# A change to a kernel

A Trainium2 kernel in raw Bass. Each change is traced through the code before it is run; then its result is given, and at the end why.

## The inputs

From the reference program:

~~~python
D_MODEL = 1024
BATCH = 1
SEQ = 512
DEPTH = 2
CHUNK = 64
QBLOCK = 128
HEAD_DIM = 64
EPS = 1e-6
H_FOX = 8
H_CHK = 8
N_LEFT_CHUNKS = 8
BAND = (N_LEFT_CHUNKS + 1) * CHUNK
REL_CLIP = 256
N_REL = CHUNK - 1 + REL_CLIP + 1
FORGET_BIAS = 3.0
H_SB = 8
H_MLA = 8
Q_LORA = 384
KV_LORA = 256
NOPE_DIM = 64
ROPE_DIM = 32
V_DIM = 64
ROPE_THETA = 10000.0
D_FF = 4 * D_MODEL
N_EVEN = (DEPTH + 1) // 2
N_ODD = DEPTH // 2
W_FOX = H_FOX * HEAD_DIM
W_CHK = H_CHK * HEAD_DIM
W_SB = H_SB * HEAD_DIM
W_MLA = H_MLA * V_DIM
SPLIT_AB = [W_FOX, W_FOX, W_FOX, H_FOX, W_CHK, W_CHK, W_CHK]
SPLIT_CD = [W_SB, W_SB, W_SB, Q_LORA, KV_LORA, ROPE_DIM]
IN_AB = sum(SPLIT_AB)
IN_CD = sum(SPLIT_CD)
MIX_AB = W_FOX + W_CHK
MIX_CD = W_SB + W_MLA
DEPTH_2 = 1
NORM_EPS = 1e-6
NEG_INF = -1e30
FORCE_SCORE = 1e9
DIFF_HEADS = 4
DIFF_VDIM = 2 * HEAD_DIM
DIFF_Q_BLOCK = 128
NSA_HEADS = 8
NSA_KV_GROUPS = 2
NSA_HPG = NSA_HEADS // NSA_KV_GROUPS
CMP_LEN = 32
CMP_STRIDE = 16
SEL_LEN = 64
WINDOW = 512
def setup_inputs(seed=0):
    out = dict(first_inputs(seed))
    for name, value in second_inputs(seed + 1).items():
        if name != "x":
            out[name + "_2"] = value
    return out
def setup_inputs(seed=0):
    import zlib
    import numpy as np
    out = dict(_drawn_inputs(seed))
    spreads = {}
    factors = {'rel_bias': 2.786,
     'q_norm': 8.0,
     'kv_norm': 5.384,
     'attn_norm_g_2': 4.949,
     'diff_subln_g_2': 7.46,
     'cmp_pe_k_2': 8.0,
     'cmp_pe_v_2': 3.51,
     'ffn_norm_g_2': 4.114,
     'final_norm_g_2': 2.808}
    for name, (base, spread) in spreads.items():
        noise = np.random.default_rng([zlib.crc32(name.encode()), seed]).standard_normal(out[name].shape)
        drawn = base * np.exp(spread * noise) if base else spread * noise
        out[name] = jnp.asarray(drawn.astype(out[name].dtype))
    for name, factor in factors.items():
        out[name] = (out[name] * factor).astype(out[name].dtype)
    return out
~~~

## The kernel

This version passes the check below. Parts that the changes do not touch are left out, as marked.

~~~python
from contextlib import ExitStack, contextmanager
import numpy as np
import concourse.bass as bass
from concourse import mybir
F32 = mybir.dt.float32
F32R = mybir.dt.float32r
I32 = mybir.dt.int32
ALU = mybir.AluOpType
ACT = mybir.ActivationFunctionType
X = mybir.AxisListType.X
P = 128
S = 512
D = 1024
KT = D // P
NB = S // P
# ... lines 16 to 18 left out
EPS = 1e-6
NEG = -1e30
Q_TILES, KV_TILES = 3, 2
C_TILES = Q_TILES + KV_TILES
# ... lines 23 to 43 left out
    at, out = 0, {}
    for name, width in spec:
# ... lines 46 to 48 left out
PC, N_PARAM = columns(PARAM_COLS)
CO, N_CONST = columns(CONST_COLS)
class Count:
    def __init__(self):
        self.now, self.loops, self.skip = 0, [], 0
    def at(self, off=0, scale=1):
        value = self.now * scale + off
        for i, per in self.loops:
            value = i * (per * scale) + value
        return value
    def past(self, least):
        return self.now > least
# ... lines 61 to 66 stand in the diff
        counts = [Count() for name in self.NAMES]
        (self.slab, self.gemm, self.step, self.out, self.hi, self.lo, self.h32, self.acc, self.rstd,
# ... lines 69 to 85 left out
AB_ITEMS = [(name, p, 8) for p in range(8) for name in "vqk"]
AB_AHEAD, AB_STEPS, HALF, TURN_AT = 30, 32, 3, 5
TABLES = {8: 0, 11: 1, 19: 2, 23: 3}
def units(items, low, high):
    at = 0
    for name, p, n in items:
        for j in range(n):
            if low <= at < high:
                if (name == "q" and j == TURN_AT) or (name == "q1" and j == 1):
# ... lines 95 to 100 stand in the diff
CD_ITEMS = [(name, p, 8) for p in range(4) for name in "vqk"] + \
           [(name, p, n) for p in range(4, 8) for name, n in (("c0", 2), ("c1", 2), ("q0", 3), ("q1", 3))]
STICK_STEPS, CD_STEPS, CD_AHEAD = 16, 32, 30
def cd_plan():
    at, out = CD_AHEAD, {}
# ... lines 106 to 110 left out
        for side in range(2):
# ... lines 112 to 119 left out
E_BASE, DIFF_STEPS, E_STEPS, E_AHEAD = 64, 16, 48, 6
# ... lines 121 to 134 left out
        tiles = [(name, p, j, 2 * KT if name == "w1" else KT) for name, p in items
                 for j in range(2 * KT if name == "w1" else KT)]
# ... lines 137 to 143 left out
    for h, tiles in enumerate(halves):
# ... lines 145 to 147 left out
E_PLAN = plan_e()
# ... lines 149 to 152 left out
    for name, p, turn in ends_of(h):
# ... lines 154 to 162 left out
def build(nc, slabs, x_in, params_in, consts_in, pos1_in, pos2_in, rel_in, lam_in, y_out):
    n_slabs = slabs.shape[0]
    rel_rows = nc.dram_tensor("rel_rows", (8, E_LEN), F32, kind="Internal").ap()
    with ExitStack() as stack:
        def sb(name, shape, dt=F32, scope=stack):
# ... lines 168 to 176 stand in the diff
        raw = sb("raw", [2, SLAB])
# ... lines 178 to 181 left out
        region = ExitStack()
# ... lines 183 to 185 left out
        region = ExitStack()
# ... lines 187 to 191 left out
        V, VT = sb("V", [2, NB, P]), sb("VT", [S])
        probs, turned = sb("probs", [2, 2, S]), sb("turned", [2, S])
        tmp = sb("tmp", [4, S])
# ... lines 195 to 198 left out
        tops, cmp_w, sub_g = sb("tops", [NB, 2]), sb("cmp_w", [NB, 2]), sb("sub_g", [1])
        neg_lam = sb("neg_lam", [1])
        rstd, rstd_in = sb("rstd", [S]), sb("rstd_in", [S])
        gain2 = sb("gain2", [KT])
        region = ExitStack()
# ... lines 204 to 207 left out
        region = ExitStack()
# ... lines 209 to 214 left out
        region = ExitStack()
# ... lines 216 to 221 stand in the diff
        blk_hi, blk_lo = sb("blk_hi", [CMP_M, CC], F32R, region), sb("blk_lo", [CMP_M, CC], F32R, region)
# ... lines 223 to 229 left out
        region = ExitStack()
# ... lines 231 to 234 left out
        region = ExitStack()
# ... lines 236 to 239 left out
        region = ExitStack()
        sq, acc, acc2 = sb("sq", [2, S], F32, region), sb("acc", [S], F32, region), sb("acc2", [S], F32, region)
        region.close()
        region = ExitStack()
        soft = sb("soft", [2, 2, S], F32, region)
        region.close()
        region = ExitStack()
        sq_e, rs = sb("sq_e", [S], F32, region), sb("rs", [S], F32, region)
        pcT = sb("pcT", [2, S], F32, region)
# ... lines 249 to 251 left out
        ident, ones = consts[:, CO["ident"]], consts[:, CO["ones"]]
        x_landed = [sem(f"x_landed{j}") for j in range(KT)]
        small_landed, pos_landed, params_landed = sem("small_landed"), sem("pos_landed"), sem("params_landed")
        forget_split, forget_full, forget_in = sem("forget_split"), sem("forget_full"), sem("forget_in")
# ... lines 256 to 258 left out
        gemm_full, gemm_free = sem("gemm_full"), sem("gemm_free")
        act_hi, act_lo = sem("act_hi"), sem("act_lo")
# ... lines 261 to 266 left out
        angles_ready, sines_ready = sem("angles_ready"), sem("sines_ready")
        gates_soft, lam_in_ready, lam_exp = sem("gates_soft"), sem("lam_sums"), sem("lam_exp")
        h32_ready, w1_used, kr_ready = sem("h32_ready"), sem("w1_used"), sem("kr_ready")
        x2_ready, blk_ready, blk_hi_ready = sem("x2_ready"), sem("blk_ready"), sem("blk_hi_ready")
        logits_ready, pc_exp, pc_ready = sem("logits_ready"), sem("pc_exp"), sem("pc_ready")
        slab_used = sem("slab_used")
# ... lines 273 to 278 stand in the diff
        qk_hi, qk_split = sem("qk_hi"), sem("qk_split")
        norm_full, mean_ready, gate_ready = sem("norm_full"), sem("mean_ready"), sem("gate_ready")
        block = stack.enter_context(nc.Block())
# ... lines 282 to 316 left out
        def _(pe):
# ... lines 318 to 329 left out
            def gemm_slab(hi, lo, tiles=KT, width=P, fresh=0, ready=None):
# ... lines 331 to 338 left out
                last.then_inc(gemm_full, 1)
                c.slab.now += 1
                c.gemm.now += 1
                if fresh:
                    c.lo.now += tiles
# ... lines 344 to 356 stand in the diff
                if kt % 4 == 0:
                    pe.wait_ge(slab_split, c.slab.at(1 + kt // 4, 2))
                last = product(G[:, c.gemm.slot, :], kt, P, h_hi[:, kt, :], h_lo[:, kt, :], kt == 0, kt == KT - 1)
            last.then_inc(gemm_full, 1)
            c.gemm.now += 1
# ... lines 362 to 392 stand in the diff
# ... lines 393 to 421 left out
            def values(s):
# ... lines 423 to 435 stand in the diff
                            last.then_inc(valued, 1)
            def early_out(n, low, high):
                slot = (c.gemm.slot + n) % 2
# ... lines 439 to 451 left out
                if high == KT:
                    last.then_inc(gemm_full, 1)
            EARLY = {27: ((0, 0, 1), (0, 1, 2)), 28: ((0, 2, 3), (0, 3, 4)), 29: ((0, 4, 5), (0, 5, 6)),
# ... lines 455 to 460 stand in the diff
# ... lines 461 to 496 left out
            norm_sum(KT)
            for j in range(Q_TILES - 1):
                gemm_slab(h_hi, h_lo)
# ... lines 500 to 520 stand in the diff
                            last = product(bank, j, P, h_hi[:, j, :], h_lo[:, j, :], j == 0, j == n - 1)
                            c.slab.now += j == n - 1
                        else:
                            if p == 4 and j == 0:
                                pe.wait_ge(act_lo, cd_lo + C_TILES)
# ... lines 526 to 529 left out
                            kt = j + (Q_TILES if name[0] == "c" else 0)
                            last = product(bank, kt, P, cn_hi[:, kt, :], cn_lo[:, kt, :], j == 0, j == n - 1,
                                           col=tile % 8 * P)
                            if tile % 8 == 7:
                                c.slab.now += 1
                                if j < n - 1:
# ... lines 536 to 544 stand in the diff
                    pe.wait_ge(taken, AB_STEPS + s - 1)
                for head in range(2):
                    pe.matmul(SC[:, 2 * b + head, i * P:w], ident_r[:, :], strict_r[:, :], start=True, stop=False,
                              skip_group_check=True)
            def cd_scores(s):
                p, i, b, w = block_of(s)
# ... lines 551 to 557 stand in the diff
                        pe.matmul(SC[:, 2 * b + head, 0:w], q[0:96, p % 2, i * P:w], k[0:96, p % 2, 0:w], start=True,
# ... lines 559 to 578 left out
            def cd_values(s):
# ... lines 580 to 598 stand in the diff
                    if s == 26 and side == 1:
                        c.lo.now += C_TILES
# ... lines 601 to 624 left out
# ... lines 625 to 637 stand in the diff
# ... lines 638 to 648 left out
                else:
                    if j % 4 == 0:
                        pe.wait_ge(slab_split, c.slab.at(1 + j // 4, 2))
                    if name == "q" and p == 0:
                        pe.wait_ge(act_lo, c.lo.at(j + 1))
                    width = 24 if name == "ng" else P
                    last = product(bank[0:width, :], j, width, h_hi[:, j, :], h_lo[:, j, :], j == 0, j == n - 1)
# ... lines 656 to 670 stand in the diff
                elif name == "gt":
# ... lines 672 to 689 left out
                elif name == "ns":
                    pe.wait_ge(sub_sq, p + 1)
# ... lines 692 to 698 stand in the diff
                elif name == "pct":
# ... lines 700 to 709 stand in the diff
# ... lines 710 to 712 left out
            def e_scores(s):
                p, i, br, w = e_step(s)
# ... lines 715 to 736 left out
            def e_compressed(s):
# ... lines 738 to 766 stand in the diff
# ... lines 767 to 769 left out
            for s in range(E_STEPS + 1):
# ... lines 771 to 776 left out
# ... lines 777 to 782 stand in the diff
                    pe.wait_ge(act_lo, c.lo.at(KT))
# ... lines 784 to 810 left out
        def _(act):
# ... lines 812 to 825 left out
            def link(ins):
                ins.then_inc(act_step, 1)
                c.link.now += 1
                act.wait_ge(act_step, c.link.at())
# ... lines 830 to 906 left out
            def even(s, w, need):
                b = s % 2
                act.wait_ge(shared, need)
                for head in range(2):
                    act.activation(probs[:, b, head, 0:w], probs[:, b, head, 0:w], ACT.Copy,
# ... lines 912 to 918 stand in the diff
# ... lines 919 to 926 left out
            act.wait_ge(forget_in, 1)
            link(act.activation(tmp[0:8, 1, :], tmp[0:8, 2, :], ACT.Abs, bias=params[0:8, PC["b_forget"]]))
            link(act.activation(tmp[0:8, 1, :], tmp[0:8, 1, :], ACT.Exp, scale=-1.0))
            act.activation(tmp[0:8, 1, :], tmp[0:8, 1, :], ACT.Ln, bias=ones[0:8, 0:1]).then_inc(gates_soft, 1)
            products(KT, AB_AHEAD)
# ... lines 932 to 944 stand in the diff
# ... lines 945 to 998 left out
            def cd_products(low, high):
# ... lines 1000 to 1006 stand in the diff
# ... lines 1007 to 1024 left out
            def soften(s):
# ... lines 1026 to 1037 left out
                if s < STICK_STEPS:
                    act.activation(c_raw[:, 0:2, 0:w], z, ACT.Relu)
# ... lines 1040 to 1046 stand in the diff
            round_norm(cn_hi, Q_TILES)
            cd_products(8, 16)
            rsqrt(rstd_in)
# ... lines 1050 to 1055 stand in the diff
                    weigh(AB_STEPS + s, (s % 4 + 1) * P)
# ... lines 1057 to 1064 stand in the diff
            project_out(gains_of("mlp1"))
# ... lines 1066 to 1109 left out
            def e_half(h):
# ... lines 1111 to 1115 left out
                for name, p, j, n in E_PLAN.get(h, ()):
# ... lines 1117 to 1119 left out
                        c.slab.now += 1
# ... lines 1121 to 1127 stand in the diff
                if h == 11:
                    blocks_high(1)
            def e_square(p):
# ... lines 1131 to 1147 stand in the diff
                if s < DIFF_STEPS:
# ... lines 1149 to 1158 stand in the diff
            act.preload_act_table(ACT.Sigmoid)
# ... lines 1160 to 1203 left out
        def _(dve):
            c = Counts()
            def link(ins):
                ins.then_inc(dve_step, 1)
                c.link.now += 1
                dve.wait_ge(dve_step, c.link.at())
# ... lines 1210 to 1248 left out
            def norm_tiles(src, gains, hi, lo, tiles):
                g = PC[gains].start
                normed(src[:, 0, :], params[:, g:g + 1], tmp[:, 0, :], rstd_in)
                for j in range(tiles):
                    if j + 1 < tiles:
                        normed(src[:, j + 1, :], params[:, g + j + 1:g + j + 2], tmp[:, (j + 1) % 2, :], rstd_in)
                    dve.wait_ge(act_hi, c.hi.at(1))
                    dve.tensor_tensor(lo[:, j, :], tmp[:, j % 2, :], hi[:, j, :].bitcast(F32),
                                      ALU.subtract).then_inc(act_lo, 1)
                    c.lo.now += 1
                    dve.wait_ge(act_lo, c.lo.at())
                    c.hi.now += 1
# ... lines 1261 to 1267 stand in the diff
            def add_out(gains=None, beside=lambda j: None, more=False, squares=True):
# ... lines 1269 to 1322 left out
# ... lines 1323 to 1329 stand in the diff
                        k = "qk".index(name)
                        dve.wait_ge(qk_hi, 2 * p + k + 1)
# ... lines 1332 to 1345 stand in the diff
                        last = dve.tensor_tensor(VT[:, :], bank, rstd[:, :], ALU.mult)
# ... lines 1347 to 1369 left out
            def take(s):
# ... lines 1371 to 1374 left out
                dve.tensor_copy(turned[:, :, 0:w], SC[:, 2 * b:2 * b + 2, 0:w]).then_inc(taken, 1)
            def shares(s):
                b = s % 2
                dve.wait_ge(weighed, 2 * (s + 1))
# ... lines 1379 to 1385 stand in the diff
                    n = TABLES[s - 2]
                    dve.wait_ge(t_landed, 16 * (n + 1))
                    dve.tensor_tensor(table[:, n % 2, :, 0:P], table[:, n % 2, :, 0:P],
                                      consts[:, CO["chunk"]][:, ::-1].unsqueeze(1).to_broadcast([P, 2, P]),
# ... lines 1390 to 1396 stand in the diff
# ... lines 1397 to 1419 left out
# ... lines 1420 to 1425 stand in the diff
                if s >= 1:
# ... lines 1427 to 1442 stand in the diff
                c.slab.now += 1
                return s
            def split_u(j, s):
                dve.wait_ge(act_hi, c.hi.at(1))
# ... lines 1447 to 1484 left out
            def cd_low_parts(low, high):
                for name, p, j, n in units(CD_ITEMS, low, high):
                    if name in "qk" and j == n - 1:
                        k = "qk".index(name)
                        dve.wait_ge(qk_hi, 16 + 2 * p + k + 1)
# ... lines 1490 to 1503 stand in the diff
# ... lines 1504 to 1537 left out
            def cd_take(s):
# ... lines 1539 to 1542 left out
                dve.tensor_copy(turned[:, :, 0:w], SC[:, 2 * b:2 * b + 2, 0:w]).then_inc(taken, 1)
            def cd_shares(s):
                b = s % 2
                dve.wait_ge(weighed, 64 + 2 * (s - STICK_STEPS + 1))
# ... lines 1547 to 1553 stand in the diff
# ... lines 1554 to 1565 left out
# ... lines 1566 to 1575 stand in the diff
                    cd_evacuated(*cd_half(s, 0))
                if s < STICK_STEPS:
# ... lines 1578 to 1585 stand in the diff
                    shared_keys((s - 11) // 4)
# ... lines 1587 to 1598 stand in the diff
            link(dve.tensor_tensor(rstd[:, :], rstd[:, :], rstd_in[:, :], ALU.mult))
            link(dve.tensor_scalar(sub_g[:, :], params[:, PC["subln"]], 1.0 - LAM_INIT, None, ALU.mult))
            e_hi, e_lo = c.hi.now, c.lo.now
# ... lines 1602 to 1620 left out
            def e_second(name, p):
# ... lines 1622 to 1640 left out
                elif name == "cs":
# ... lines 1642 to 1648 left out
                    dve.tensor_tensor(p4, p4, cmp_w[:, :, :].unsqueeze(3).to_broadcast([P, NB, 2, 32]),
# ... lines 1650 to 1659 stand in the diff
                    dve.wait_ge(valued, e_valued(4 * (p - 1)))
                if name == "pct" and p >= 2:
                    dve.wait_ge(valued, e_valued(DIFF_STEPS + 8 * (p - 1)))
                if name in ROTATED:
                    if E_ROPE[name, p] > 1:
# ... lines 1665 to 1671 stand in the diff
                    last = dve.tensor_tensor(VT[:, :], bank, rstd[:, :], ALU.mult)
                elif name == "ng":
# ... lines 1674 to 1679 left out
                    last = dve.tensor_copy({"vt": V[:, p % 2, :, :], "vst": V_sel[:, :, :], "vwt": V_win[:, :, :]}[name],
                                           bank)
# ... lines 1682 to 1743 left out
            def e_combine(s):
                b, w = s % 2, e_step(s)[3]
                dve.wait_ge(halved, s + 1)
                dve.scalar_tensor_tensor(probs[:, b, 0, 0:w], probs[:, b, 0, 0:w], share[:, b, 0:1], probs[:, b, 1, 0:w],
# ... lines 1748 to 1754 stand in the diff
            dve.memset(V_cmp[:, :], 0.0)
            link(dve.memset(pcT[64:128, :, :], 0.0))
            for h in range(-E_AHEAD, 0):
                e_half(h)
# ... lines 1759 to 1771 stand in the diff
# ... lines 1772 to 1774 left out
                                             ALU.mult, ALU.mult)
# ... lines 1776 to 1781 stand in the diff
# ... lines 1782 to 1845 left out
    tiles = []
# ... lines 1847 to 1876 left out
    for first, tiles in ((0, 8), (8, 8), (16, 6)):
# ... lines 1878 to 1944 left out
~~~

## The check

Each version is built for the chip and then run in the instruction-level simulator with its race detector on. The run must end, and the outputs must be finite and agree with the reference within bounds. A version can fail by a data race, a semaphore race, a deadlock, NaN or inf, wrong values, a read of memory that it has not written, or a refusal by the build. The simulator fills memory that was never written with NaN and refuses most reads of bytes that still belong to an earlier tile. The race detector takes semaphore waits and drains, with what follows from them, as order. Queue order serves between TensorE's matmuls and transposes, except in the row-tile case below; on another engine it does not order a compute instruction's write after an earlier compute instruction's read, whatever the distance. It also counts as data races, when nothing orders them, two engines on one PSUM bank and 32-partition quadrant, reads included; two matmuls from different row tiles of one tiling mode into one bank and quadrant; and two Pool instructions in which different Q7 cores both read or both write the same 16 partitions, the cores being counted from each operand's start partition. A wait on an engine's compute instruction covers its earlier compute instructions. Most reads of SBUF or PSUM bytes last written under another tensor's name are refused, padding included.

## Change 1, to the kernel above

~~~diff
--- before.py
+++ after.py
@@ -61,6 +61,13 @@
     @property
     def slot(self):
         return (self.now - self.skip) % 2
+    def settle(self, slot):
+        self.skip = (self.now - slot) % 2
+def ring(begun, slot):
+    order = (2, slot, 1 - slot)
+    banks = {item: order[n % 3] for n, item in enumerate(begun)}
+    last = order[(len(begun) - 1) % 3]
+    return banks, 1 - last if last < 2 else slot
 class Counts:
     NAMES = ("slab", "gemm", "step", "out", "hi", "lo", "h32", "acc", "rstd", "rope", "ln", "link", "norm", "gate")
     def __init__(self):
@@ -95,6 +102,8 @@
                     yield "vt", p, 0, 0
                 yield name, p, j, n
             at += 1
+def begun_in(tiles):
+    return [(name, p) for name, p, j, n in tiles if j == 0]
 def half(s, side):
     low = AB_AHEAD + (2 * s + side) * HALF
     return low, low + HALF
@@ -168,9 +177,9 @@
             return scope.enter_context(nc.sbuf_tensor(name, [P] + list(shape), dt))
         def sem(name):
             return stack.enter_context(nc.semaphore(name))
-        G = stack.enter_context(nc.psum_tensor("gemm_banks", [P, 2, S], F32))
+        G = stack.enter_context(nc.psum_tensor("gemm_banks", [P, 3, S], F32))
         SC = stack.enter_context(nc.psum_tensor("score_banks", [P, 4, S], F32))
-        OB = stack.enter_context(nc.psum_tensor("out_banks", [P, 2, S], F32))
+        OB = stack.enter_context(nc.psum_tensor("out_bank", [P, S], F32))
         x = sb("x", [KT, S])
         h_hi, h_lo = sb("h_hi", [KT, S], F32R), sb("h_lo", [KT, S], F32R)
         u_hi, u_lo = sb("u_hi", [KT, S], F32R), sb("u_lo", [KT, S], F32R)
@@ -216,6 +225,7 @@
         k_sel, k_win = sb("k_sel", [S], F32, region), sb("k_win", [S], F32, region)
         V_sel, V_win = sb("V_sel", [NB, P], F32, region), sb("V_win", [NB, P], F32, region)
         kcmp, V_cmp = sb("kcmp", [CQ], F32, region), sb("V_cmp", [P], F32, region)
+        o_raw = sb("o_raw", [S], F32, region)
         gates = sb("gates", [NB, 24], F32, region)
         sc_c, pc = sb("sc_c", [NB, CQ], F32, region), sb("pc", [NB, CQ], F32, region)
         blk = sb("blk", [CMP_M, CC], F32, region)
@@ -273,6 +283,7 @@
         halved, blk_lo_ready = sem("halved"), sem("blk_lo_ready")
         hid_exp, hid_ready, gate_exp = sem("hid_exp"), sem("hid_ready"), sem("gate_exp")
         sub_sq, sub_rstd, sub_scaled = sem("sub_sq"), sem("sub_rstd"), sem("sub_scaled")
+        out_copied = sem("out_copied")
         scored, maxed, weighed = sem("scored"), sem("maxed"), sem("weighed")
         shared, evened, flipped = sem("shared"), sem("evened"), sem("flipped")
         taken, valued = sem("taken"), sem("valued")
@@ -344,13 +355,13 @@
             def norm_sum(squares, sums=None, bank=1):
                 c.acc.now += squares
                 pe.wait_ge(acc_ready, c.acc.at())
-                pe.matmul(OB[:, bank, :], ones, (acc if sums is None else sums)[:, :], start=True,
+                pe.matmul(OB[:, :] if bank else SC[:, 3, :], ones, (acc if sums is None else sums)[:, :], start=True,
                           stop=True).then_inc(norm_full, 1)
             pe.wait_ge(forget_split, 2)
             for kt in range(KT):
                 pe.wait_ge(act_lo, c.lo.at(kt + 1))
                 for n, (w, h) in enumerate(((wf_hi, h_hi), (wf_hi, h_lo), (wf_lo, h_hi))):
-                    last = pe.matmul(OB[0:8, 0, :], w[:, kt, :], h[:, kt, :], start=(kt == 0 and n == 0),
+                    last = pe.matmul(OB[0:8, :], w[:, kt, :], h[:, kt, :], start=(kt == 0 and n == 0),
                                      stop=(kt == KT - 1 and n == 2), skip_group_check=True)
                 if kt == KT - 1:
                     last.then_inc(forget_full, 1)
@@ -362,31 +373,42 @@
             c.slab.now += 1
             c.lo.now += KT
             pe.wait_ge(small_landed, 16)
-            norm_sum(KT)
+            norm_sum(KT, bank=0)
             pe.wait_ge(masks_ready, 3)
-            vt_done = {}
+            used, done = {}, {}
+            def enter_ring(begun):
+                banks, after = ring(begun, c.gemm.slot)
+                used.clear()
+                done.clear()
+                used.update({1 - c.gemm.slot: c.gemm.now - 1, c.gemm.slot: c.gemm.now - 2})
+                return banks, after
+            def open_ring(bank):
+                if used.get(bank, -1) >= 0:
+                    pe.wait_ge(gemm_free, used[bank] + 1)
+                return G[:, bank, :]
+            def close_ring(last, bank, name, p):
+                last.then_inc(gemm_full, 1)
+                used[bank] = c.gemm.now
+                c.gemm.now += 1
+                done[name, p] = c.gemm.at()
+            ab_banks, ab_after = enter_ring(begun_in(units(AB_ITEMS, KT, 8 * len(AB_ITEMS))))
+            done["v", 0] = 1
             def products(low, high):
                 for name, p, j, n in units(AB_ITEMS, low, high):
-                    bank = G[:, c.gemm.slot, :]
+                    at = ab_banks[name, p]
                     if name == "vt":
-                        pe.wait_ge(gemm_free, c.gemm.at())
-                        bank = G[:, 1 - c.gemm.slot, :]
+                        pe.wait_ge(gemm_free, done["v", p])
+                        bank = open_ring(at)
                         for t in range(NB):
                             last = pe.transpose(bank[:, t * P:(t + 1) * P], VT[:, t * P:(t + 1) * P], ident)
-                        last.then_inc(gemm_full, 1)
-                        c.gemm.now += 1
-                        c.gemm.skip += 1
-                        vt_done[p] = c.gemm.at()
+                        close_ring(last, at, name, p)
                         continue
-                    if j == 0:
-                        if c.gemm.past(1):
-                            pe.wait_ge(gemm_free, c.gemm.at(-1))
+                    bank = open_ring(at) if j == 0 else G[:, at, :]
                     if j % 4 == 0:
                         pe.wait_ge(slab_split, c.slab.at(1 + j // 4, 2))
                     last = product(bank, j, P, h_hi[:, j, :], h_lo[:, j, :], j == 0, j == n - 1)
                     if j == n - 1:
-                        last.then_inc(gemm_full, 1)
-                        c.gemm.now += 1
+                        close_ring(last, at, name, p)
                         c.slab.now += 1
             def block_of(s):
                 return s // 4, s % 4, s % 2, (s % 4 + 1) * P
@@ -423,13 +445,13 @@
                 p, i, b, w = block_of(s)
                 pe.wait_ge(taken, s + 1)
                 if i == 0:
-                    pe.wait_ge(gemm_free, vt_done[p])
-                    if p >= 2:
-                        pe.wait_ge(act_lo, c.lo.at(p - 1))
+                    pe.wait_ge(gemm_free, done["vt", p])
+                    if p >= 1:
+                        pe.wait_ge(act_lo, c.lo.at(p))
                 for j in range(i + 1):
                     for head in range(2):
                         chans = slice(HEAD * head, HEAD * (head + 1))
-                        last = pe.matmul(OB[chans, p % 2, i * P:w], V[:, p % 2, j, chans],
+                        last = pe.matmul(OB[chans, i * P:w], V[:, p % 2, j, chans],
                                          turned[:, head, j * P:(j + 1) * P], start=(j == 0), stop=(j == i),
                                          skip_group_check=True)
                         if j == i:
@@ -455,6 +477,8 @@
                      30: ((1, 0, 1), (1, 1, 2)), 31: ((1, 2, 3), (1, 3, 4)), 32: ((0, 6, 7), (1, 4, 5))}
             def beside(s, side):
                 if s in EARLY:
+                    if s == min(EARLY) and side == 0:
+                        c.gemm.settle(ab_after)
                     early_out(*EARLY[s][side])
                 else:
                     products(*half(s, side))
@@ -500,21 +524,19 @@
             gemm_slab(h_hi, h_lo, width=64)
             for j in range(KV_TILES):
                 gemm_slab(h_hi, h_lo)
-            cd_done = {}
+            cd_banks, cd_after = enter_ring(begun_in(units(CD_ITEMS, 0, 1000)))
             cd_lo = c.lo.at()
             marks["cd_lo"] = cd_lo
             def cd_products(low, high):
                 for name, p, j, n in units(CD_ITEMS, low, high):
-                    bank = G[:, c.gemm.slot, :]
+                    at = cd_banks[name, p]
                     if name == "vt":
-                        pe.wait_ge(gemm_free, c.gemm.at())
-                        bank = G[:, 1 - c.gemm.slot, :]
+                        pe.wait_ge(gemm_free, done["v" if p < 4 else "c1", p])
+                        bank = open_ring(at)
                         for t in range(NB):
                             last = pe.transpose(bank[:, t * P:(t + 1) * P], VT[:, t * P:(t + 1) * P], ident)
-                        c.gemm.skip += 1
                     else:
-                        if j == 0:
-                            pe.wait_ge(gemm_free, c.gemm.at(-1))
+                        bank = open_ring(at) if j == 0 else G[:, at, :]
                         if p < 4:
                             if j % 4 == 0:
                                 pe.wait_ge(slab_split, c.slab.at(1 + j // 4, 2))
@@ -536,9 +558,7 @@
                                     last.then_inc(slab_used, 1)
                         if j < n - 1:
                             continue
-                    last.then_inc(gemm_full, 1)
-                    c.gemm.now += 1
-                    cd_done[name, p] = c.gemm.at()
+                    close_ring(last, at, name, p)
             def cd_bias(s):
                 p, i, b, w = block_of(s)
                 if s >= 2:
@@ -551,7 +571,7 @@
                 if p >= 4:
                     pe.wait_ge(taken, AB_STEPS + s - 1)
                     if i == 0:
-                        pe.wait_ge(gemm_free, cd_done["q1", p])
+                        pe.wait_ge(gemm_free, done["q1", p])
                         pe.wait_ge(kr_ready, min(p - 3, 2))
                     for head in range(2):
                         q, k = ((QT, KTT), (QM, KM))[head]
@@ -580,19 +600,21 @@
                 p, i, b, w = block_of(s)
                 pe.wait_ge(taken, AB_STEPS + s + 1)
                 if i == 0:
-                    pe.wait_ge(gemm_free, cd_done["vt", p])
-                    if p >= 2:
-                        pe.wait_ge(act_lo, cd_lo + C_TILES + p - 1)
+                    pe.wait_ge(gemm_free, done["vt", p])
+                    if p >= 1:
+                        pe.wait_ge(act_lo, cd_lo + C_TILES + p)
                 for j in range(i + 1):
                     for head in range(2):
                         chans = slice(HEAD * head, HEAD * (head + 1))
-                        last = pe.matmul(OB[chans, p % 2, i * P:w], V[:, p % 2, j, chans],
+                        last = pe.matmul(OB[chans, i * P:w], V[:, p % 2, j, chans],
                                          turned[:, head, j * P:(j + 1) * P], start=(j == 0), stop=(j == i),
                                          skip_group_check=True)
                         if j == i:
                             last.then_inc(valued, 1)
             def cd_beside(s, side):
                 if s in EARLY:
+                    if s == min(EARLY) and side == 0:
+                        c.gemm.settle(cd_after)
                     early_out(*EARLY[s][side])
                 else:
                     cd_products(*cd_half(s, side))
@@ -625,13 +647,12 @@
             for n in range(2, KT):
                 gemm_slab(u_hi, u_lo)
             mlp()
-            e_done = {}
+            e_banks, e_after = enter_ring(begun_in(e for h in sorted(E_PLAN) for e in E_PLAN[h]))
             e_lo = c.lo.at(KT)
             marks["e_lo"] = e_lo
             def e_tile(name, p, j, n):
-                bank = G[:, c.gemm.slot, :]
-                if j == 0:
-                    pe.wait_ge(gemm_free, c.gemm.at(-1))
+                at = e_banks[name, p]
+                bank = open_ring(at) if j == 0 else G[:, at, :]
                 if name == "w1":
                     if j == 0:
                         pe.wait_ge(blk_lo_ready, p + 1)
@@ -656,15 +677,17 @@
                     if j == n - 1:
                         c.slab.now += 1
                 if j == n - 1:
-                    last.then_inc(gemm_full, 1)
-                    c.gemm.now += 1
+                    close_ring(last, at, name, p)
                     if name == "q" and p == 0:
                         c.lo.now += KT
                         norm_sum(2 * KT)
                         norm_sum(0, acc2, 0)
+            TURNED = {"vt": "v", "vst": "vs", "vwt": "vw", "gt": "ng", "tk": "w1"}
             def e_turn(name, p):
-                pe.wait_ge(gemm_free, c.gemm.at())
-                bank = G[:, 1 - c.gemm.slot, :]
+                at = e_banks[name, p]
+                if name in TURNED:
+                    pe.wait_ge(gemm_free, done[TURNED[name], p])
+                bank = open_ring(at)
                 if name in ("vt", "vst", "vwt"):
                     for t in range(NB):
                         last = pe.transpose(bank[:, t * P:(t + 1) * P], VT[:, t * P:(t + 1) * P], ident)
@@ -692,7 +715,7 @@
                     last = pe.matmul(bank, ones, sq_e[:, :], start=True, stop=True)
                 elif name == "cs":
                     pe.wait_ge(rope_ready, E_ROPE["nq", p])
-                    pe.wait_ge(gemm_free, e_done["w2", 0])
+                    pe.wait_ge(gemm_free, done["w2", 0])
                     for i in range(NB):
                         last = pe.matmul(bank[:, i * CQ:(i + 1) * CQ], QT[:, p % 2, i * P:(i + 1) * P], kcmp[:, :],
                                          start=True, stop=True)
@@ -700,10 +723,7 @@
                     pe.wait_ge(pc_ready, p + 1)
                     for i in range(NB):
                         last = pe.transpose(bank[0:CQ, i * P:(i + 1) * P], pc[:, i, :], ident)
-                last.then_inc(gemm_full, 1)
-                c.gemm.now += 1
-                c.gemm.skip += 1
-                e_done[name, p] = c.gemm.at()
+                close_ring(last, at, name, p)
             def e_half(h):
                 for name, p, j, n in E_PLAN.get(h, ()):
                     if n == 1:
@@ -738,29 +758,34 @@
                 p, i, br, w = e_step(s)
                 if br == 1:
                     if i == 0:
-                        pe.wait_ge(gemm_free, max(e_done["pct", p], e_done["w2", 1]))
-                        pe.wait_ge(act_lo, e_lo + p + 3)
-                    pe.matmul(OB[:, p % 2, i * P:w], V_cmp[:, :], pcT[:, p % 2, i * P:w], start=True, stop=False,
+                        pe.wait_ge(gemm_free, max(done["pct", p], done["w2", 1]))
+                        if p == 0:
+                            pe.wait_ge(out_copied, 4)
+                            pe.wait_ge(sub_sq, 4)
+                        else:
+                            pe.wait_ge(act_lo, e_lo + 4 + p)
+                    pe.matmul(OB[:, i * P:w], V_cmp[:, :], pcT[:, p % 2, i * P:w], start=True, stop=False,
                               skip_group_check=True)
             def e_values(s):
                 p, i, br, w = e_step(s)
                 pe.wait_ge(taken, E_BASE + s + 1)
                 if br == 0:
                     if i == 0:
-                        pe.wait_ge(gemm_free, e_done["vt", p])
-                        if p >= 2:
-                            pe.wait_ge(act_lo, e_lo + p - 1)
+                        pe.wait_ge(gemm_free, done["vt", p])
+                        if p >= 1:
+                            pe.wait_ge(out_copied, p)
+                            pe.wait_ge(sub_sq, p)
                     for j in range(i + 1):
-                        last = pe.matmul(OB[:, p % 2, i * P:w], V[:, p % 2, j, :], turned[:, 0, j * P:(j + 1) * P],
+                        last = pe.matmul(OB[:, i * P:w], V[:, p % 2, j, :], turned[:, 0, j * P:(j + 1) * P],
                                          start=(j == 0), stop=(j == i), skip_group_check=True)
                     last.then_inc(valued, 1)
                     return
                 if p == 0 and i == 0:
-                    pe.wait_ge(gemm_free, e_done[("vst", "vwt")[br - 1], 0])
+                    pe.wait_ge(gemm_free, done[("vst", "vwt")[br - 1], 0])
                 for j in range(i + 1):
                     for head in range(2):
                         chans = slice(HEAD * head, HEAD * (head + 1))
-                        last = pe.matmul(OB[chans, p % 2, i * P:w], (V_sel, V_win)[br - 1][:, j, chans],
+                        last = pe.matmul(OB[chans, i * P:w], (V_sel, V_win)[br - 1][:, j, chans],
                                          turned[:, head, j * P:(j + 1) * P], start=False, stop=(br == 2 and j == i),
                                          skip_group_check=True)
                         if j == i:
@@ -777,6 +802,7 @@
                 if s >= 1:
                     e_compressed(s - 1)
                     e_values(s - 1)
+            c.gemm.settle(e_after)
             for n in range(KT):
                 gemm_slab(h_hi, h_lo)
                 if n == 0:
@@ -912,7 +938,7 @@
                                    scale=share[:, b, head:head + 1]).then_inc(evened, 1)
             def mixed(p):
                 act.wait_ge(valued, 8 * (p + 1))
-                act.activation(u_hi[:, p, :], OB[:, p % 2, :], ACT.Copy).then_inc(act_hi, 1)
+                act.activation(u_hi[:, p, :], OB[:, :], ACT.Copy).then_inc(act_hi, 1)
             def bias_table(s):
                 if s in TABLES:
                     n = TABLES[s]
@@ -932,13 +958,13 @@
             act.wait_ge(rel_ready, 3)
             act.dma_start(rel_rows, table[0:8, 1, :, :].rearrange("p a b -> p (a b)")[:, 0:E_LEN]).then_inc(rel_stored, 16)
             for s in range(AB_STEPS + 1):
+                if s % 4 == 1 and s >= 5:
+                    mixed((s - 5) // 4)
                 if s < AB_STEPS:
                     weigh(s, (s % 4 + 1) * P)
                 products(*half(s, 0))
                 if s < AB_STEPS:
                     even(s, (s % 4 + 1) * P, s + 1)
-                if s % 4 == 1 and s >= 5:
-                    mixed((s - 5) // 4)
                 bias_table(s)
                 products(*half(s, 1))
             mixed(7)
@@ -1000,7 +1026,6 @@
                 for name, p, j, n in units(CD_ITEMS, low, high):
                     if name == "vt":
                         c.gemm.now += 1
-                        c.gemm.skip += 1
                         continue
                     last = j == n - 1
                     c.gemm.now += last
@@ -1040,7 +1065,7 @@
                     act.activation(part, part, ACT.Ln, bias=ones[:, 0:1]).then_inc(softened, 1)
             def cd_mixed(p):
                 act.wait_ge(valued, 64 + 8 * (p + 1))
-                act.activation(u_hi[:, p, :], OB[:, p % 2, :], ACT.Copy).then_inc(act_hi, 1)
+                act.activation(u_hi[:, p, :], OB[:, :], ACT.Copy).then_inc(act_hi, 1)
             marks["latent_act"] = marks["slabs_used"] = 0
             cd_products(0, 8)
             rsqrt(rstd_in)
@@ -1050,6 +1075,8 @@
             round_norm(cn_hi[:, Q_TILES:, :], KV_TILES)
             cd_products(16, CD_AHEAD)
             for s in range(CD_STEPS + 1):
+                if s % 4 == 1 and s >= 5:
+                    cd_mixed((s - 5) // 4)
                 if s <= STICK_STEPS:
                     soften(s)
                 if STICK_STEPS <= s < CD_STEPS:
@@ -1057,8 +1084,6 @@
                 cd_products(*cd_half(s, 0))
                 if STICK_STEPS <= s < CD_STEPS:
                     even(s, (s % 4 + 1) * P, AB_STEPS + s - STICK_STEPS + 1)
-                if s % 4 == 1 and s >= 5:
-                    cd_mixed((s - 5) // 4)
                 cd_products(*cd_half(s, 1))
             cd_mixed(7)
             c.hi.now += KT
@@ -1121,7 +1146,6 @@
                     if j == n - 1:
                         if n == 1:
                             c.gemm.now += 1
-                            c.gemm.skip += 1
                         elif name != "q" or p > 0:
                             gemm_slab()
                         e_end(name, p)
@@ -1131,17 +1155,22 @@
                 act.wait_ge(valued, e_valued(4 * (p + 1)))
                 if p >= 1:
                     act.wait_ge(act_lo, marks["e_lo"] + p)
-                act.activation(sq_e[:, :], OB[:, p % 2, :], ACT.Square).then_inc(sub_sq, 1)
+                act.activation(sq_e[:, :], OB[:, :], ACT.Square).then_inc(sub_sq, 1)
+                act.activation(o_raw[:, :], OB[:, :], ACT.Copy).then_inc(out_copied, 1)
             def e_halve(s):
                 b, w = s % 2, e_step(s)[3]
                 act.wait_ge(shared, 48 + s + 1)
                 act.activation(probs[:, b, 1, 0:w], probs[:, b, 1, 0:w], ACT.Copy, scale=share[:, b, 1:2]).then_inc(halved, 1)
             def e_mixed(p):
                 act.wait_ge(valued, e_valued(DIFF_STEPS + 8 * (p + 1)))
-                act.activation(u_hi[:, 4 + p, :], OB[:, p % 2, :], ACT.Copy).then_inc(act_hi, 1)
+                act.activation(u_hi[:, 4 + p, :], OB[:, :], ACT.Copy).then_inc(act_hi, 1)
             for h in range(-E_AHEAD, 0):
                 e_half(h)
             for s in range(E_STEPS + 1):
+                if s % 4 == 1 and 5 <= s <= DIFF_STEPS + 1:
+                    e_square((s - 5) // 4)
+                if s % 8 == 1 and s > DIFF_STEPS + 8:
+                    e_mixed((s - DIFF_STEPS - 9) // 8)
                 if s < E_STEPS:
                     weigh(E_BASE + s, e_step(s)[3])
                 e_half(2 * s)
@@ -1149,10 +1178,6 @@
                     e_halve(s)
                 elif s < E_STEPS:
                     even(s, e_step(s)[3], 48 + s + 1)
-                if s % 4 == 1 and 5 <= s <= DIFF_STEPS + 1:
-                    e_square((s - 5) // 4)
-                if s % 8 == 1 and s > DIFF_STEPS + 8:
-                    e_mixed((s - DIFF_STEPS - 9) // 8)
                 e_half(2 * s + 1)
             e_mixed(3)
             c.hi.now += KT
@@ -1261,7 +1286,7 @@
             def mean(width, tile, bank=1):
                 dve.wait_ge(norm_full, c.norm.at(1))
                 c.norm.now += 1
-                dve.tensor_scalar(tile[:, :], OB[:, bank, :], 1.0 / width, EPS, ALU.mult,
+                dve.tensor_scalar(tile[:, :], OB[:, :] if bank else SC[:, 3, :], 1.0 / width, EPS, ALU.mult,
                                   ALU.add).then_inc(mean_ready, 1)
                 dve.wait_ge(rstd_ready, c.rstd.at(1))
                 c.rstd.now += 1
@@ -1323,7 +1348,7 @@
             dve.wait_ge(lam_exp, 1)
             link(dve.scalar_tensor_tensor(neg_lam[:, :], small[:, 3:4], -LAM_INIT, small[:, 2:3], ALU.add,
                                           ALU.subtract))
-            mean(D, rstd)
+            mean(D, rstd, 0)
             def low_parts(low, high):
                 for name, p, j, n in units(AB_ITEMS, low, high):
                     if n and j == n - 1 and name in "qk":
@@ -1332,14 +1357,15 @@
                         hi, lo = ((q_hi, q_lo), (k_hi, k_lo))[k]
                         dve.tensor_tensor(lo[:, p % 2, :], tmp[:, k, :], hi[:, p % 2, :].bitcast(F32),
                                           ALU.subtract).then_inc(qk_split, 1)
+            ab_banks, ab_after = ring(begun_in(units(AB_ITEMS, KT, 8 * len(AB_ITEMS))), 1 - c.gemm.slot)
+            ab_banks["v", 0] = c.gemm.slot
             def evacuated(low, high):
                 for name, p, j, n in units(AB_ITEMS, low, high):
                     if name != "vt" and j < n - 1:
                         continue
-                    bank = G[:, c.gemm.slot ^ (name == "vt"), :]
+                    bank = G[:, ab_banks[name, p], :]
                     dve.wait_ge(gemm_full, c.gemm.at(1))
                     c.gemm.now += 1
-                    c.gemm.skip += name == "vt"
                     if name == "vt":
                         last = dve.tensor_copy(V[:, p % 2, :, :], bank)
                     elif name == "v":
@@ -1379,7 +1405,7 @@
                 dve.reciprocal(share[:, b, :], mass[:, b, :]).then_inc(shared, 1)
             def mixed(p):
                 dve.wait_ge(act_hi, c.hi.at(p + 1))
-                dve.tensor_tensor(u_lo[:, p, :], OB[:, p % 2, :], u_hi[:, p, :].bitcast(F32),
+                dve.tensor_tensor(u_lo[:, p, :], OB[:, :], u_hi[:, p, :].bitcast(F32),
                                   ALU.subtract).then_inc(act_lo, 1)
             def bias_table(s):
                 if s - 2 in TABLES:
@@ -1390,7 +1416,7 @@
                                       ALU.add).then_inc(t_ready, 1)
             evacuated(0, KT)
             dve.wait_ge(forget_full, 1)
-            dve.tensor_tensor(tmp[0:8, 2, :], OB[0:8, 0, :], rstd[0:8, :], ALU.mult).then_inc(forget_in, 1)
+            dve.tensor_tensor(tmp[0:8, 2, :], OB[0:8, :], rstd[0:8, :], ALU.mult).then_inc(forget_in, 1)
             evacuated(KT, 2 * KT)
             dve.wait_ge(gates_soft, 1)
             link(dve.tensor_scalar(tmp[0:8, 2, :], tmp[0:8, 2, :], params[0:8, PC["b_forget"]], 0.0, ALU.add, ALU.min))
@@ -1420,6 +1446,8 @@
             for s in range(AB_STEPS + 1):
                 if s < AB_STEPS:
                     maxima(s, (s % 4 + 1) * P, ab_masks(s))
+                if s % 4 == 1 and s >= 5:
+                    mixed((s - 5) // 4)
                 if s >= 1:
                     low_parts(*half(s - 1, 1))
                 evacuated(*half(s, 0))
@@ -1427,16 +1455,15 @@
                     take(s - 1)
                 if s < AB_STEPS:
                     shares(s)
-                if s % 4 == 1 and s >= 5:
-                    mixed((s - 5) // 4)
                 low_parts(*half(s, 0))
                 evacuated(*half(s, 1))
                 bias_table(s)
             mixed(7)
             c.hi.now += KT
             c.lo.now += KT
+            c.gemm.settle(ab_after)
             def relu():
-                s = c.gemm.slot
+                s = c.gemm.now % 2
                 dve.scalar_tensor_tensor(tmp[:, s, :], result(), 0.0, rstd[:, :], ALU.max,
                                          ALU.mult).then_inc(gemm_free, 1)
                 dve.wait_ge(gemm_free, c.gemm.at())
@@ -1490,14 +1517,14 @@
                         hi, lo = ((q_hi, q_lo), (k_hi, k_lo))[k]
                         dve.tensor_tensor(lo[:, p % 2, :], tmp[:, k, :], hi[:, p % 2, :].bitcast(F32),
                                           ALU.subtract).then_inc(qk_split, 1)
+            cd_banks, cd_after = ring(begun_in(units(CD_ITEMS, 0, 1000)), c.gemm.slot)
             def cd_evacuated(low, high):
                 for name, p, j, n in units(CD_ITEMS, low, high):
                     if name != "vt" and j < n - 1:
                         continue
-                    bank = G[:, c.gemm.slot ^ (name == "vt"), :]
+                    bank = G[:, cd_banks[name, p], :]
                     dve.wait_ge(gemm_full, c.gemm.at(1))
                     c.gemm.now += 1
-                    c.gemm.skip += name == "vt"
                     if p >= 4 and name != "vt":
                         dve.wait_ge(scored, 64 + 8 * (p - 1))
                     if name == "vt":
@@ -1547,7 +1574,7 @@
                 dve.reciprocal(share[:, b, :], mass[:, b, :]).then_inc(shared, 1)
             def cd_mixed(p):
                 dve.wait_ge(act_hi, c.hi.at(p + 1))
-                dve.tensor_tensor(u_lo[:, p, :], OB[:, p % 2, :], u_hi[:, p, :].bitcast(F32),
+                dve.tensor_tensor(u_lo[:, p, :], OB[:, :], u_hi[:, p, :].bitcast(F32),
                                   ALU.subtract).then_inc(act_lo, 1)
             def shared_keys(par):
                 dve.wait_ge(scored, 64 + 2 * (12 + 4 * par))
@@ -1566,10 +1593,14 @@
             for s in range(CD_STEPS + 1):
                 if STICK_STEPS <= s < CD_STEPS:
                     maxima(AB_STEPS + s, (s % 4 + 1) * P, [c_raw[:, 2, S - (s % 4 + 1) * P:S]] * 2)
+                if s % 4 == 1 and s > STICK_STEPS:
+                    cd_mixed((s - 5) // 4)
                 if s >= 1:
                     cd_low_parts(*cd_half(s - 1, 1))
                 if s <= STICK_STEPS:
                     cd_evacuated(*cd_half(s, 0))
+                if s % 4 == 1 and 5 <= s < STICK_STEPS:
+                    cd_mixed((s - 5) // 4)
                 if s >= 1:
                     cd_take(s - 1)
                 if s > STICK_STEPS:
@@ -1578,8 +1609,6 @@
                     stick(s)
                 elif s < CD_STEPS:
                     cd_shares(s)
-                if s % 4 == 1 and s >= 5:
-                    cd_mixed((s - 5) // 4)
                 cd_low_parts(*cd_half(s, 0))
                 cd_evacuated(*cd_half(s, 1))
                 if s in (11, 15):
@@ -1587,12 +1616,13 @@
             cd_mixed(7)
             c.hi.now += KT
             c.lo.now += KT
+            c.gemm.settle(cd_after)
             add_out(gains_of("mlp1"))
             mlp(gain2, more=True)
             mean(D, rstd_in)
             dve.wait_ge(norm_full, c.norm.at(1))
             c.norm.now += 1
-            link(dve.scalar_tensor_tensor(rstd[:, :], OB[:, 0, :], 1.0 / D, tmp[:, 2, :], ALU.mult, ALU.mult))
+            link(dve.scalar_tensor_tensor(rstd[:, :], SC[:, 3, :], 1.0 / D, tmp[:, 2, :], ALU.mult, ALU.mult))
             dve.tensor_scalar(rstd[:, :], rstd[:, :], EPS, None, ALU.add).then_inc(mean_ready, 1)
             dve.wait_ge(rstd_ready, c.rstd.at(1))
             c.rstd.now += 1
@@ -1650,10 +1680,11 @@
                                       ALU.mult).then_inc(pc_ready, 1)
                 elif name == "ns":
                     dve.wait_ge(sub_rstd, p + 1)
-                    dve.scalar_tensor_tensor(sq_e[:, :], OB[:, p % 2, :], sub_g[:, :], rs[:, :], ALU.mult,
+                    dve.scalar_tensor_tensor(sq_e[:, :], o_raw[:, :], sub_g[:, :], rs[:, :], ALU.mult,
                                              ALU.mult).then_inc(sub_scaled, 1)
+            e_banks, e_after = ring(begun_in(e for h in sorted(E_PLAN) for e in E_PLAN[h]), c.gemm.slot)
             def e_first(name, p, turn):
-                bank = G[:, c.gemm.slot ^ turn, :]
+                bank = G[:, e_banks[name, p], :]
                 if name == "v" and p == 1:
                     dve.wait_ge(x2_ready, 8)
                 if name == "vt" and p >= 2:
@@ -1665,7 +1696,6 @@
                         dve.wait_ge(rope_ready, E_ROPE[name, p] - 1)
                 dve.wait_ge(gemm_full, c.gemm.at(1))
                 c.gemm.now += 1
-                c.gemm.skip += turn
                 if name in ROTATED:
                     last = dve.tensor_tensor(tmp[:, 0, :], bank, rstd[:, :], ALU.mult)
                 elif name in ("v", "vc", "vs", "vw"):
@@ -1748,7 +1778,7 @@
                                          ALU.mult, ALU.add).then_inc(evened, 1)
             def e_mixed(p):
                 dve.wait_ge(act_hi, c.hi.at(4 + p + 1))
-                dve.tensor_tensor(u_lo[:, 4 + p, :], OB[:, p % 2, :], u_hi[:, 4 + p, :].bitcast(F32),
+                dve.tensor_tensor(u_lo[:, 4 + p, :], OB[:, :], u_hi[:, 4 + p, :].bitcast(F32),
                                   ALU.subtract).then_inc(act_lo, 1)
             wide_mask(sin1, "causal")
             dve.memset(kcmp[:, :], 0.0)
@@ -1759,13 +1789,13 @@
             for s in range(E_STEPS + 1):
                 if s < E_STEPS:
                     maxima(E_BASE + s, e_step(s)[3], [sin1[:, S - e_step(s)[3]:S]] * 2)
+                if s % 8 == 1 and s > DIFF_STEPS + 8:
+                    e_mixed((s - DIFF_STEPS - 9) // 8)
                 e_half(2 * s)
                 if s >= 1:
                     e_take(s - 1)
                 if s < E_STEPS:
                     e_shares(s)
-                if s % 8 == 1 and s > DIFF_STEPS + 8:
-                    e_mixed((s - DIFF_STEPS - 9) // 8)
                 e_half(2 * s + 1)
                 if s < DIFF_STEPS:
                     e_combine(s)
@@ -1776,6 +1806,7 @@
             e_mixed(3)
             c.hi.now += KT
             c.lo.now += KT
+            c.gemm.settle(e_after)
             for n in range(KT):
                 tokens(tmp[:, n % 2, :])
                 c.gate.now += 2
~~~

### Trace

1. Hunks in diff order.
- `settle` and `ring` are added: bank order `(2, slot, 1 - slot)` by begin order.
- `begun_in` lists items at `j == 0`.
- `G` goes from 2 to 3 banks, `OB` from 2 to 1.
- `o_raw` (2 KiB per partition) and the semaphore `out_copied` are added.
- `norm_sum`/`mean` use `SC[:, 3, :]` for bank 0; the forget gate uses `OB[0:8, :]`.
- PE `products`, `cd_products`, `e_tile`, `e_turn` use `open_ring`/`close_ring`; `done` replaces three dictionaries.
- PE values wait one block sooner on `act_lo`, and on `out_copied`/`sub_sq` in the last phase.
- ACT: `mixed`, `cd_mixed`, `e_square`, `e_mixed` move to the head of a step; `e_square` also copies to `o_raw`; the skips go.
- DVE: banks come from `ring`, the mixes move, `relu` uses `now % 2`, `ns` reads `o_raw`, and `settle` follows each phase.

2. PSUM size: 3 + 4 + 1 = 8 banks of 2 KiB, exactly what the Trainium skill gives per partition. The sum fits. `o_raw` is 2 KiB in one region; the total cannot be formed from the printed lines.

3. Do PE and DVE name the same AB banks? PE has `c.gemm.now` = 1 after v0, so slot 1 and order (2, 1, 0). DVE calls `ring(..., 1 - c.gemm.slot)` with now = 0, which also gives 1, and `ab_banks["v", 0]` = 0. Begun: q0 bank 2, vt0 bank 1, k0 bank 0, v1 bank 2, q1 bank 1, vt1 bank 0. Both sides agree.

4. Can a bank be reopened before it is read? `used` starts as `{0: 0, 1: -1}`. k0 opens bank 0 and waits `gemm_free` >= 1, the evacuation of v0. v1 opens bank 2 and waits on q0's real close index, which counts vt0 closing before q0. DVE walks the same `units`, so it meets vt before q's last tile too. Inside AB and CD only one transpose falls inside an open product, so three banks suffice.

5. End of AB: 23 + 8 = 31 items, the last (k7) at index 30, bank 2. `ring` returns `slot` = 1, which held q7. The close order is vt7, q7, k7, so q7 is at now-2; a wait for `now - 1` frees covers it. `half(26, 1)` ends at 192, so step 27 starts with nothing open, and DVE's `settle(ab_after)` has the same count of 32.

6. End of CD: blocks 0 to 3 give 16 items, blocks 4 to 7 give 20, total 36. The final begun item is vt7 (index 35, `order[2]` = 1-slot); q1 of block 7 is index 34, `order[1]` = slot. vt is yielded at `name == "q1" and j == 1`, so vt closes first and q1 last. `ring` returns `1 - last` = slot, which is q1's bank. Does the next projection then write while DVE still reads q1? A wait of `c.gemm.at(-1)` would leave just q1's evacuation uncovered; a wait of `c.gemm.at()` would cover it. The wait in `early_out` is in lines left out.

7. Could another wait close step 6? `cd_scores(27)` waits `taken` for 32 + 26, i.e. `cd_take(25)`. DVE issues that in iteration 26, after all evacuations of iteration 25 and before those of 26. So q1 evacuated by iteration 25 is covered, and one evacuated in iteration 26 is not. If `cd_values(26)` stands before the first early tile, `cd_take(26)` covers both. `cd_plan` and that loop's order are left out too. The hazard stays open, a possible PSUM race only if all three unseen places fall badly.

8. `OB` in AB: ACT reads in `mixed(0)` after `valued` 8, DVE reads after `act_hi`, and PE's block 1 waits `act_lo` at `c.lo.at(1)`. The two reads are ordered by `act_hi`, the next write by `act_lo`. Does it deadlock? ACT's step 5 mix needs values of step 3, which need `take(3)` in DVE's iteration 4. PE needs the mix only for values of step 4; DVE's iteration 5 reaches it after `maxima(5)`, whose scores need no mix. No cycle shows. At block 7 the wait is `at(7)`, met by `mixed(6)`.

9. CD mixes: at s = 5 DVE runs `cd_evacuated`, then `cd_mixed(0)`, then `cd_take(4)`; at s = 17 the mix comes before the low parts. ACT mixes at the step head, on values of the preceding block. PE's `cd_lo + C_TILES + p` counts the five latent tiles and p mixes. The counts agree.

10. `SC[:, 3, :]` as a sum bank: at the start it keeps the sum off the forget accumulation in `OB`. DVE's mean precedes its later evacuations; block scores need the q and k those produce, which orders the bank. In the last phase two sums go to `OB` and `SC` bank 3, and DVE reads both before evacuating q0. The forget read of `OB` precedes vt0's evacuation, awaited through `done["vt", 0]`.

11. Last phase, differential heads: `e_square` reads `OB` twice on ACT, raising `sub_sq` and `out_copied`; PE waits both at `p`. `o_raw` is read by DVE after `sub_rstd`, which follows the copy on ACT. The next copy waits `act_lo` at `e_lo + p`, raised after DVE's read. Writer and reader are ordered both ways. `e_square(1)` at s = 9 needs `ns` of block 0 earlier in the plan, whose lines are left out.

12. Last phase, compressed heads: at s = 16, p = 0, PE waits 4 on both semaphores. For p = 1 it waits `e_lo + 5`, four low parts plus `e_mixed(0)`, which ACT and DVE reach at the head of iteration 25. PE needs that in the same iteration, after scores. This closes.

13. Transposes formerly waited for all evacuations. `TURNED` now names each source: v, vs, vw, ng, w1. `cs` keeps `rope_ready` and w2; `pct` keeps `pc_ready`; `ns` keeps `sub_sq`. Three turns inside one open product would wrap onto its bank; `plan_e` is left out, so this is not decided.

14. `relu` uses `now % 2` for `tmp`. ACT drops its printed skips, and any left over from AB would be eight, an even number, so parity agrees with DVE. DVE's own `G` bank still follows `slot` after `settle`. The operands remain legal: ACT and DVE read PSUM, and PE writes it.

15. Weighing: the riskiest new access is the first early projection into q1's bank after CD. It closes if `early_out` waits for every evacuation, if q1 ends by iteration 25, or if values come first; no printed line proves a miss. The `OB` reuse, a certain hazard if wrong, is closed by `pe.wait_ge(act_lo, cd_lo + C_TILES + p)` and its fellows. The forecast is a pass, with a PSUM race as the leading alternative.

Verdict before the run: it passes the check (chance of passing: 59 in 100).

### Result

The version failed with a data race.

~~~text
PsumBankConflict: PSUM bank conflict (core 0): DVE READ(gemm_banks) and the earlier PE WRITE(gemm_banks) both use PSUM bank 1, partitions 64-95, and nothing orders them: the earlier instruction is PE instruction #3900 and engine DVE is only synchronized with PE instructions through #3891.
Prior Instruction I-3965 :  PE Matmult out=[dt.float32@gemm_banks_set+512:[[1536, 128], [1, 512]]] in=[dt.float32r@u_hi_set:[[4096, 128], [1, 512]], dt.float32r@w_lo_set+1024:[[2048, 128], [1, 128]]] start_tensor_calc=False stop_tensor_calc=False tile_size=(128, 128) tile_position=(0, 0) 
Current Instruction I-14015 : DVE TensorScalarPtr wait:S[scored]>=112 out=[dt.float32@tmp_set+132096:[[2048, 32], [1, 512]]] in=[dt.float32@gemm_banks_set+98816:[[1536, 32], [1, 512]], 0.10206207261596575, dt.float32@cos1_set+32768:[[512, 32], [1, 512]]] op0=AluOpType.mult reverse0=False op1=AluOpType.mult reverse1=False apply_transpose=False is_tensor_scalar_addr=False is_scalar_tensor_tensor=True is_tensor_tensor_scan=False negate_second_output=False 
~~~

## Trying a fix

Step 6 found it. The bank 1 PE write #3900 (`u_hi` tile 0) is the first early projection; the DVE read waits `scored` 112, so block 7. DVE knows PE only through #3891. `ring` must choose the other bank from the last item closed, whichever phase calls it.

~~~diff
--- before.py
+++ after.py
@@ -64,8 +64,9 @@
     def settle(self, slot):
         self.skip = (self.now - slot) % 2
-def ring(begun, slot):
+def ring(tiles, slot):
+    begun, closing = tiles
     order = (2, slot, 1 - slot)
     banks = {item: order[n % 3] for n, item in enumerate(begun)}
-    last = order[(len(begun) - 1) % 3]
+    last = banks[closing]
     return banks, 1 - last if last < 2 else slot
 class Counts:
@@ -104,5 +105,7 @@
             at += 1
 def begun_in(tiles):
-    return [(name, p) for name, p, j, n in tiles if j == 0]
+    tiles = list(tiles)
+    name, p, j, n = tiles[-1]
+    return [(name, p) for name, p, j, n in tiles if j == 0], (name, p)
 def half(s, side):
     low = AB_AHEAD + (2 * s + side) * HALF
~~~

After CD the first projection now takes the bank of vt7, closed before q1, so a wait for all evacuations but the last suffices. AB still ends on k7 in bank 2 and keeps its slot. PE and DVE share the helper, so their parities stay equal. The last phase is the remaining risk: its plan is unseen, three turns inside one product would reuse an open bank, and its waits have not yet been checked by a run. Chance of passing: 75 in 100.

The patched version stopped with an error in the simulator.

~~~text
RuntimeError: I-6266: start=True matmul into gemm_banks clears the has_written bits of its PSUM bank on partitions 0-127 while an accumulation group is still open there (no stop=True yet): that group's next start=False matmul would overwrite its partial sums instead of accumulating
~~~

### A second try, on top of the first

The first fault is gone and one it hid shows: the run passed the end of CD and stopped at I-6266. A `start=True` matmul enters a `gemm_banks` bank whose group is still open. `ring` counts begun items modulo 3, so an item begun three places after a product gets that product's bank although it has not closed. CD and AB put one turn inside a product, so likely `E_PLAN` puts three or more, as step 13 feared. `open_ring` does not help: `used` records only closed items. A repair must give each beginning item a closed bank, such as the least recently closed one, identically on PE and DVE. `ring` is that common place; replaying begins and closes there also yields the slot after the phase.

~~~diff
--- before.py
+++ after.py
@@ -65,9 +65,11 @@
         self.skip = (self.now - slot) % 2
 def ring(tiles, slot):
-    begun, closing = tiles
-    order = (2, slot, 1 - slot)
-    banks = {item: order[n % 3] for n, item in enumerate(begun)}
-    last = banks[closing]
-    return banks, 1 - last if last < 2 else slot
+    free, banks = [2, slot, 1 - slot], {}
+    for name, p, j, n in tiles:
+        if j == 0:
+            banks[name, p] = free.pop(0)
+        if j >= n - 1:
+            free.append(banks[name, p])
+    return banks, next(bank for bank in free if bank < 2)
 class Counts:
     NAMES = ("slab", "gemm", "step", "out", "hi", "lo", "h32", "acc", "rstd", "rope", "ln", "link", "norm", "gate")
@@ -105,7 +107,5 @@
             at += 1
 def begun_in(tiles):
-    tiles = list(tiles)
-    name, p, j, n = tiles[-1]
-    return [(name, p) for name, p, j, n in tiles if j == 0], (name, p)
+    return list(tiles)
 def half(s, side):
     low = AB_AHEAD + (2 * s + side) * HALF
~~~

An open product's bank leaves the free list until its close, so no turn can enter it, and each reopening waits for that bank's recorded evacuation. The slot afterwards is never the last closed bank. AB and CD banks change too, but toward the least recently closed. The risks are a repeated name and block in the unseen plan, and untested waits on `OB`, `o_raw` or the banks later in the last phase. Chance of passing: 77 in 100.

The patched version passed the check.

The passing run confirms both repairs together: the race after CD and the open group are gone. The patched version was not run on a chip. It cures the faults, with no whole-queue wait added and the three-bank rotation kept. That `E_PLAN` holds three or more turns inside one product was a guess at left-out lines; the second message names an open group in `gemm_banks`, not the phase or the count. That turns wrapped there is inferred from the modulo in `ring` and from the passing run. `begun_in` now only copies its tiles, so its name misleads.

## Why change 1 failed

A bank may go to a new item only after its last item has closed, and `settle` may name bank 0 or 1, but not the one closed last; both follow from close order, not begin order. Before the change every turn took `1 - c.gemm.slot` and raised `skip`, so no number of turns met the open product, and the next product took the turn's bank. By the PSUM page of the Trainium skill, overlapping PE writes and VectorE reads of one bank and quadrant are errors with wrong data.

The trace in hindsight. Step 6 found the exact collision, with correct indices. Step 7 then left it as "a possible PSUM race only if all three unseen places fall badly", and step 15 forecast a pass.

Printed lines said more. `if s == 26 and side == 1:` followed by `c.lo.now += C_TILES` retires the latents on the PE side at the end of half (26, 1), which points to CD products running up to there. Step 7's own count then leaves q1's evacuation, in DVE iteration 26, uncovered by `cd_take(25)`. The printed two-bank idiom `pe.wait_ge(gemm_free, c.gemm.at(-1))` protects only the older bank, so `settle` had to name that one. The wait in `early_out` itself is left out; the race shows that it did not cover q1's evacuation.

Step 13 named the second fault, turns wrapping onto an open product's bank, and left it undecided; step 15 did not weigh it. It came true once the first was mended. In the patched version an open bank is not in `free`.

To carry over. When a bank rotation is handed back to a two-slot scheme whose wait leaves the newest evacuation uncovered, check that the settled slot is not the bank closed last, using close order wherever one item opens and closes inside another. Check too that no item nested in an open one can be given its bank.
